# A change to a kernel

A Trainium2 kernel in Tile. Each change is traced through the code before it is run; then its result is given, and at the end why.

## The inputs

From the reference program:

~~~python
D_MODEL = 1024
BATCH = 1
SEQ = 512
DEPTH = 1
MLA_HEADS = 8
MLA_Q_LORA = 256
MLA_KV_LORA = 128
MLA_NOPE = 64
MLA_ROPE = 32
MLA_V = 64
MLA_QK = MLA_NOPE + MLA_ROPE
MLA_WIDTH = MLA_HEADS * MLA_V
ROPE_THETA = 10000.0
FOX_HEADS = 8
FOX_HEAD_DIM = 64
FOX_WIDTH = FOX_HEADS * FOX_HEAD_DIM
Q_BLOCK = 128
IN_SPLIT_SIZES = (MLA_Q_LORA, MLA_KV_LORA, MLA_ROPE, FOX_WIDTH, FOX_WIDTH, FOX_WIDTH, FOX_HEADS, D_MODEL, D_MODEL)
IN_COLS = MLA_Q_LORA + MLA_KV_LORA + MLA_ROPE + 3 * FOX_WIDTH + FOX_HEADS + 2 * D_MODEL
N_EXPERTS = 64
N_GROUPS = 8
TOPK_GROUPS = 4
TOP_K = 6
D_EXPERT = 256
D_SHARED = 256
ROUTED_SCALE = 2.5
EXPERT_BLOCK = 128
N_MOD = 6
NORM_EPS = 1e-6
NEG_INF = -1e30
HEAD_DIM = 64
H_NSA = 4
H_DIL = 6
H_SB = 6
DIL_PAIRS = ((128, 1), (512, 4), (2048, 16))
N_DIL_GROUPS = len(DIL_PAIRS)
H_PER_DIL = H_DIL // N_DIL_GROUPS
CMP_LEN = 32
CMP_STRIDE = 16
CMP_HIDDEN = 128
SEL_BLOCK = 64
SEL_TOPK = 16
WIN_NSA = 512
D_FF = 4 * D_MODEL
RMS_EPS = 1e-6
def setup_inputs(seed=0):
    out = dict(first_inputs(seed))
    for name, value in second_inputs(seed + 1).items():
        if name != "x":
            out[name + "_2"] = value
    return out
def setup_inputs(seed=0):
    import zlib
    import numpy as np
    out = dict(_drawn_inputs(seed))
    spreads = {}
    factors = {'g_mix_norm': 3.141,
     'g_q_lat': 8.0,
     'g_kv_lat': 6.682,
     'norm_mix_2': 4.624,
     'norm_mlp_2': 3.387,
     'qk_gain_nsa_2': 8.0,
     'qk_gain_dil_2': 8.0,
     'cmp_pe_2': 2.871}
    for name, (base, spread) in spreads.items():
        noise = np.random.default_rng([zlib.crc32(name.encode()), seed]).standard_normal(out[name].shape)
        drawn = base * np.exp(spread * noise) if base else spread * noise
        out[name] = jnp.asarray(drawn.astype(out[name].dtype))
    for name, factor in factors.items():
        out[name] = (out[name] * factor).astype(out[name].dtype)
    return out
~~~

## The kernel

This version passes the check below. Parts that the changes do not touch are left out, as marked.

~~~python
import math
from contextlib import ExitStack
from itertools import chain, islice
import numpy as np
import concourse.bass as bass
import concourse.tile as tile
from concourse import mybir
from concourse.bass import ds
from concourse._compat import with_exitstack
F32 = mybir.dt.float32
F32R = mybir.dt.float32r
BF = mybir.dt.bfloat16
# ... lines 13 to 15 left out
OP = mybir.AluOpType
AX = mybir.AxisListType
T, D, NCH = 512, 1024, 4
KC = D // 128
NEG = -1e30
EPS = 1e-6
def const_table():
# ... lines 23 to 39 left out
    for g, (w, r) in enumerate(((128, 1), (512, 4), (2048, 16))):
# ... lines 41 to 46 left out
        self.hi, self.lo = hi, lo
class Kern:
    def __init__(self, ctx, tc, I, out):
        self.ctx, self.tc, self.nc, self.I, self.out = ctx, tc, tc.nc, I, out
# ... lines 51 to 53 left out
        self.ps = ctx.enter_context(tc.tile_pool(name="ps", bufs=1, space=bass.MemoryType.PSUM))
    RAW, HALF = 2048, 1024
    NHI, NLO = 3, 3
    def raw(self, n):
        return self.rp.tile([128, self.RAW], F32, name="raw", bufs=self.nraw)[:, :n]
    def hilo(self, n):
        hi = self.wp.tile([128, self.HALF], F32R, name="whi", bufs=self.NHI)[:, :n]
        lo = self.wp.tile([128, self.HALF], F32R, name="wlo", bufs=self.NLO)[:, :n]
        return hi, lo
    def acc(self, name="acc"):
        return self.ps.tile([128, 512], F32, name=name, tag="acc", bufs=4)
    def sps(self, name="s"):
        return self.ps.tile([128, 512], F32, name=name, tag="s", bufs=2)
    def tps(self, name="t"):
        return self.ps.tile([128, 512], F32, name=name, tag="t", bufs=2)
    def split(self, src, hi, lo):
        self.nc.scalar.activation(hi, src, AF.Copy)
        return self.nc.vector.tensor_tensor(lo, src, hi.bitcast(F32), op=OP.subtract)
# ... lines 72 to 74 left out
    def pe(self, d):
        if self.chain is not None:
            if self.chain:
                self.order(self.chain[-1], d)
            self.chain = [d]
        return d
    def load_w(self, w, c0, n, k0=0, nk=KC):
        r = self.raw(nk * n).rearrange("p (k n) -> p k n", n=n)
        self.nc.sync.dma_start(r, w.rearrange("(k p) n -> p k n", p=128)[:, k0:k0 + nk, c0:c0 + n])
        return r
    def split_w(self, r, after=None):
        _, nk, n = r.shape
        hi, lo = self.hilo(nk * n)
        hi = hi.rearrange("p (k n) -> p k n", n=n)
        lo = lo.rearrange("p (k n) -> p k n", n=n)
        d = self.split(r, hi, lo)
        if after is not None:
            self.order(after, d)
        return Split(hi, lo)
    def mm3(self, out, lh, ll, rh, rl, start, stop):
        mm = self.nc.tensor.matmul
        mm(out, lh, rh, start=start, stop=False)
        mm(out, lh, rl, start=False, stop=False)
        mm(out, ll, rh, start=False, stop=stop)
    def stream(self, w, c0, n, nk=KC, k0=0):
        r = self.load_w(w, c0, n, k0, nk)
        h = min(nk, self.HALF // n)
        parts = [self.split_w(r[:, j:j + h]) for j in range(0, nk, h)]
        class B:
            def hi(_, k, s):
                return parts[k // h].hi[:, k % h, s]
            def lo(_, k, s):
                return parts[k // h].lo[:, k % h, s]
        return B()
    def proj(self, out, wb, s, act, nk=KC, ts=slice(None)):
        for k in range(nk):
            self.mm3(out[:, ts], wb.hi(k, s), wb.lo(k, s), act.hi[:, k, ts], act.lo[:, k, ts],
                     start=(k == 0), stop=(k == nk - 1))
    def proj_parts(self, out, wb, s, act):
        for k in range(KC):
            self.mm3(out, wb.hi(k, s), wb.lo(k, s), act.hi[:, k, :], act.lo[:, k, :], start=(k == 0), stop=(k == KC - 1))
# ... lines 116 to 119 left out
    def consts(self, between=()):
        between = iter(between)
        nc, keep, I = self.nc, self.keep, self.I
        self.cst = keep.tile([128, 8], F32, name="cst")
        nc.sync.dma_start(self.cst, I["cst"][:, :8])
        with self.tc.tile_pool(name="cs", bufs=1) as tp:
# ... lines 126 to 133 left out
            self.before = keep.tile([128, 128], BF, name="before")
# ... lines 135 to 144 left out
        at = 0
# ... lines 146 to 151 left out
        for _ in between:
# ... lines 153 to 161 left out
    def mod_load(self, half, k2):
        r = self.raw(2048).rearrange("p (k g n) -> p k g n", k=2, g=2)
# ... lines 164 to 168 left out
    def mod_first(self, pool, half, p):
        nc, I = self.nc, self.I
        if half == 0:
            self.condb = pool.tile([128, KC, 32], F32, name="condb")
            self.nc.scalar.activation(self.condb, self.cond[:, :, None].to_broadcast([128, KC, 32]), AF.Copy)
        for g in range(2):
            nc.tensor.matmul(p[32 * g:32 * g + 32], self.ones[0:1, 0:32], self.brow[:, 2 * g + half, :], start=True, stop=False)
        for k2 in range(4):
            r = self.modr.pop(0) if self.modr else list(self.mod_load(half, k2))[0]
            for u in range(2):
                k = 2 * k2 + u
                for g in range(2):
                    self.mod_last = nc.tensor.matmul(p[32 * g:32 * g + 32], self.condb[:, k, :], r[:, u, g, :],
                                                     start=False, stop=(k == KC - 1))
# ... lines 183 to 192 left out
        nc, I = self.nc, self.I
# ... lines 194 to 211 left out
    def rsqrt(self, y, ms, t):
# ... lines 213 to 215 left out
        for _ in range(3):
# ... lines 217 to 219 left out
    def rstd(self, srcs, st, scr, width=D, after=None):
        nc, n = self.nc, len(srcs)
        for j, src in enumerate(srcs):
# ... lines 223 to 229 left out
    def softmax_p(self, wk, s_ps, n):
# ... lines 231 to 233 left out
        P = wk.tile([128, 512], F32, name="P", tag="P", bufs=4)
# ... lines 235 to 246 left out
    def run(g):
        for _ in g:
            pass
    @staticmethod
    def mix(g, *fs):
        f = chain(*fs)
        for _ in g:
            next(f, None)
        Kern.run(f)
    def causal_pair(self, wk, qs, ks, vs, o):
        nc = self.nc
        PTs = []
        for hs in range(2):
            PT = wk.tile([128, 4, 512], F32, name="PT", tag="PT", bufs=2)
            PTs.append(PT)
            for i in range(NCH):
                n = (i + 1) * 128
                s = self.sps()
                nc.tensor.matmul(s[:, :n], qs[hs][:, i * 128:n], ks[hs][:, :n], start=True, stop=False)
# ... lines 266 to 292 left out
            kk = pool.tile([128, 512], F32, name="kk", tag="w2k", bufs=4)
# ... lines 294 to 308 left out
    def phase_a(self, ffn):
        nc, tc, I = self.nc, self.tc, self.I
# ... lines 311 to 313 left out
        hp = right.enter_context(tc.tile_pool(name="ah", bufs=1, side="right"))
        hT = Split(hp.tile([128, KC, T], F32R, name="hh", tag="hh"), hp.tile([128, KC, T], F32R, name="hl", tag="hl"))
# ... lines 316 to 324 left out
        def early():
            for k2 in range(2):
                for g, r in enumerate(self.mod_load(0, k2)):
# ... lines 328 to 350 left out
        def lat_w(j):
            if j not in lws:
                lws[j] = self.split_w(lraw[j // 2][:, 2 * (j % 2):2 * (j % 2) + 2])
# ... lines 354 to 360 left out
        def h_cols(half, p):
# ... lines 362 to 366 left out
            for j in range(4):
# ... lines 368 to 377 left out
                self.split(f, hT.hi[:, k, :], hT.lo[:, k, :])
# ... lines 379 to 382 left out
        def latents(half):
            for kk in range(4 * half, 4 * half + 4):
                wb, k = lat_w(kk // 2), kk % 2
                for c in range(NCH):
                    cc = slice(c * 128, (c + 1) * 128)
                    self.mm3(ps[c][:, :NL], hT.hi[:, kk, cc], hT.lo[:, kk, cc], wb.hi[:, k], wb.lo[:, k],
                             kk == 0, kk == KC - 1)
# ... lines 390 to 396 left out
        ps = [self.acc() for _ in range(NCH)]
# ... lines 398 to 403 left out
        def fox_qk(g, parts=(0, 1), bank=self.acc):
            for tl, base, row in [((fqt, 416, 64), (fkt, 928, 65))[j] for j in parts]:
                wb = self.stream(w, base + g * 256, 256)
                for j in range(2):
# ... lines 408 to 411 left out
                    yield from self.proj_parts(p, wb, slice(j * 128, (j + 1) * 128), hT)
# ... lines 413 to 417 left out
        lts = [unit("lat") for _ in range(2)]
        class Lat:
            def __getitem__(_, i):
# ... lines 421 to 423 left out
        for c in range(NCH):
            nc.scalar.activation(lat[:, c, 0:256], ps[c][:, 0:256], AF.Square, accum_out=ls[:, c:c + 1])
            nc.scalar.activation(lat[:, c, 256:384], ps[c][:, 256:384], AF.Square, accum_out=ls[:, 4 + c:5 + c])
# ... lines 427 to 432 left out
        for c in range(NCH):
            nc.vector.tensor_scalar(lat[:, c, 0:256], ps[c][:, 0:256], ls[:, 16 + c:17 + c], None, op0=OP.mult)
            nc.scalar.activation(lat[:, c, 256:384], ps[c][:, 256:384], AF.Copy, scale=ls[:, 20 + c:21 + c])
            nc.scalar.activation(lat[:, c, 384:416], ps[c][:, 384:416], AF.Copy)
            nc.vector.tensor_tensor(lf[:, c, :], ps[c][:, 416:424], bf, op=OP.add)
        for j, (o, jo, gn, gj) in enumerate(((qlat, 0, "g_q_lat", 0), (qlat, 1, "g_q_lat", 1), (kvlat, 0, "g_kv_lat", 0))):
# ... lines 439 to 497 left out
        hi, lo = self.hilo(1024)
# ... lines 499 to 505 left out
        for pr in range(4):
            g = pr // 2
            if pr % 2 == 0:
                px = self.sps("px")
                for k in range(2):
                    s = slice(768 + g * 128, 768 + (g + 1) * 128)
                    self.mm3(px, wqs[k].hi[:, s], wqs[k].lo[:, s], qlat.hi[:, k, :], qlat.lo[:, k, :], k == 0, k == 1)
# ... lines 513 to 515 left out
            for u in range(2):
# ... lines 517 to 519 left out
                for k in range(2):
                    s = slice(h * 96, (h + 1) * 96)
                    self.mm3(p[:96], wqs[k].hi[:, s], wqs[k].lo[:, s], qlat.hi[:, k, :], qlat.lo[:, k, :],
# ... lines 523 to 530 left out
            self.mm3(p, khv.hi[:, s], khv.lo[:, s], kvlat.hi[:, 0, :], kvlat.lo[:, 0, :], True, True)
# ... lines 532 to 538 left out
            if pr % 2:
                v_t.append(unit("vm").rearrange("p a (b n) -> p (a b) n", n=256))
                for c in range(NCH):
                    p = self.acc()
                    cc = slice(c * 128, (c + 1) * 128)
                    s = slice(512 + g * 256, 512 + (g + 1) * 256)
                    self.mm3(p[:, :256], kvlat.hi[:, 0, cc], kvlat.lo[:, 0, cc], khv.hi[:, s], khv.lo[:, s], True, True)
                    nc.scalar.activation(v_t[g][:, c, :], p[:, :256], AF.Copy)
        om = Split(ap.tile([128, 4, T], F32R, name="omh", tag="o0"), ap.tile([128, 4, T], F32R, name="oml", tag="o1"))
        of = Split(ap.tile([128, 4, T], F32R, name="ofh", tag="o2"), ap.tile([128, 4, T], F32R, name="ofl", tag="o3"))
# ... lines 549 to 554 left out
        def fox_v(g):
            wb = self.stream(w, 1440 + g * 256, 256)
            fv = unit("fv").rearrange("p a (b n) -> p (a b) n", n=256)
            fvt.append(fv)
            for c in range(NCH):
                p = self.acc()
                cc = slice(c * 128, (c + 1) * 128)
                for k in range(KC):
                    self.mm3(p[:, :256], hT.hi[:, k, cc], hT.lo[:, k, cc], wb.hi(k, ar), wb.lo(k, ar),
                             k == 0, k == KC - 1)
# ... lines 565 to 570 left out
        def gates(b):
            t = unit("gt")
            gt.append(t)
            wb = self.stream(w, 1960 + b * 256, 256)
            for j in range(2):
                p = self.acc()
                yield from self.proj_parts(p, wb, slice(j * 128, (j + 1) * 128), hT)
# ... lines 578 to 586 left out
        def mod_some(n):
            for _ in range(n):
# ... lines 589 to 599 left out
        mg = Split(hp.tile([128, KC, T], F32R, name="mgh", tag="hh"), hp.tile([128, KC, T], F32R, name="mgl", tag="hl"))
# ... lines 601 to 621 left out
        xr = self.xres
        with tc.tile_pool(name="wo", bufs=1, side="right") as wo:
            mgate = wo.tile([128, D], F32, name="mgate")
            for half in range(2):
                ps = [self.acc() for _ in range(4)]
                for kk in range(KC):
                    if kk % 2 == 0:
                        r = self.load_w(I["w_out"][0], 0, D, kk, 2)
                    if half == 0 and kk == 4:
                        self.rowcast(mgate, self.modd[0:1, :])
                        for i in range(NCH):
                            nc.sync.dma_start(xr[:, i, :], I["x"][0, i * 128:(i + 1) * 128, :])
# ... lines 634 to 639 left out
                    wb = self.split_w(r[:, kk % 2:kk % 2 + 1])
                    for c in range(2):
                        cc = slice((2 * half + c) * 128, (2 * half + c + 1) * 128)
                        for n in range(2):
                            s = slice(n * 512, (n + 1) * 512)
                            self.mm3(ps[2 * c + n], mg.hi[:, kk, cc], mg.lo[:, kk, cc], wb.hi[:, 0, s], wb.lo[:, 0, s],
                                     kk == 0, kk == KC - 1)
                for c in range(2):
                    for n in range(2):
                        s = slice(n * 512, (n + 1) * 512)
                        f = wo.tile([128, 512], F32, name="of", bufs=2)
                        nc.vector.tensor_tensor(f, ps[2 * c + n], mgate[:, s], op=OP.mult)
                        x = xr[:, 2 * half + c, s]
# ... lines 653 to 673 left out
    E = 64
# ... lines 675 to 686 left out
    def parts(self, p):
        a, out = 0, []
        for j, n in enumerate(self.kind(p)[0]):
# ... lines 690 to 692 left out
    def experts(self, p):
        share, ranks, _ = self.kind(p)
        return [j for j in range(len(share)) if ranks is None or ranks[j] is not None]
    def open_head(self):
# ... lines 697 to 700 left out
        hp = self.hp = self.hd.enter_context(self.tc.tile_pool(name="bh", bufs=1))
# ... lines 702 to 705 left out
        self.wro = hp.tile([128, KC, self.E], F32, name="wro")
        self.wsg = hp.tile([128, KC, 256], F32, name="wsg")
        self.wsu = hp.tile([128, KC, 256], F32, name="wsu")
        self.h2T = hp.tile([128, KC, T], F32, name="h2T")
# ... lines 710 to 713 left out
    def ffn_norm(self, half):
        nc, hp, hT = self.nc, self.hp, self.h2T
        xr = [self.xres[:, 2 * half + c, :] for c in range(2)]
# ... lines 717 to 719 left out
        rs = self.rstd(xr, st, lambda j: scr)
        for c in range(2):
            i = 2 * half + c
            h2 = np_.tile([128, D], F32, name="h2", bufs=2)
            nc.vector.scalar_tensor_tensor(h2, xr[c], rs[c], self.af, op0=OP.mult, op1=OP.mult)
            nc.vector.tensor_tensor(h2, h2, self.shf, op=OP.add)
            nc.sync.dma_start(self.h2d[i * 128:(i + 1) * 128, :], h2)
            for h in range(2):
# ... lines 728 to 733 left out
                if h:
                    nc.vector.tensor_copy(hT[sl], t4)
                else:
                    nc.scalar.activation(hT[sl], t4, AF.Copy)
# ... lines 738 to 757 left out
    def route(self, h):
        nc, hp, hT, E = self.nc, self.hp, self.h2T, self.E
        cs = slice(2 * h, 2 * h + 2)
        sco, M, cho, gs = (t[:, cs] for t in (self.sco, self.M, self.cho, self.gs))
        pl = self.sps("lg")
        for c in range(2):
            for k in range(KC):
                self.routed = nc.tensor.matmul(pl[:, c * E:(c + 1) * E], hT[:, k, (2 * h + c) * 128:(2 * h + c + 1) * 128], self.wro[:, k],
                                 start=(k == 0), stop=(k == KC - 1))
# ... lines 767 to 789 left out
        nc.vector.tensor_copy(self.Mb[:, cs], M)
# ... lines 791 to 796 left out
    def gu(self, h):
# ... lines 798 to 801 left out
        if t < self.NP + self.NX:
            return self.raw(2048)
        return self.spare()
    def last(self):
        return self.rp.tile([128, self.RAW], F32, name="raws")
# ... lines 807 to 812 left out
    def spare(self):
        return self.ep.tile([128, self.RAW], F32, name="rawl", bufs=self.NY)
    def load_gu(self, r, sel, e, h):
        r = r.rearrange("p (u k n) -> p u k n", u=2, k=4)
        for u, name in enumerate(("w_exp_gate", "w_exp_up")):
# ... lines 818 to 850 left out
    def slots_T(self, xg):
        nc, ep = self.nc, self.ep
        xT = ep.tile([128, KC, 128], F32, name="xT", bufs=2)
# ... lines 854 to 863 left out
    def expert_h(self, parts, xT, gate, name="hs"):
        nc, ep = self.nc, self.ep
        pg = self.acc()
        for kk in range(KC):
            for a, b, ws in parts:
                self.pe(nc.tensor.matmul(pg[a:b].rearrange("p (u n) -> p u n", u=2), xT[:, kk, a:b], ws[kk // 4][:, kk % 4], start=(kk == 0), stop=(kk == KC - 1)))
# ... lines 870 to 873 left out
    def hidden_T(self, hs):
# ... lines 875 to 878 left out
        hT = ep.tile([128, 2, 128], F32, name="hT")
        nc.scalar.activation(hT, t[:, :256].rearrange("p (j n) -> p j n", j=2), AF.Copy)
        return hT
    def expert_out(self, parts, hT, y=None):
        nc, ep = self.nc, self.ep
        y = y or Split(ep.tile([128, D], F32R, name="yh"), ep.tile([128, D], F32R, name="yl"))
        for h in range(2):
            p = self.acc()
            s = slice(h * 512, (h + 1) * 512)
            for j in range(2):
                for a, b, ws in parts:
                    self.pe(nc.tensor.matmul(p[a:b], hT[:, j, a:b], ws[2 + j][:, s], start=(j == 0), stop=(j == 1)))
# ... lines 891 to 898 left out
    def combine(self, done, cs=range(NCH)):
        nc, xr = self.nc, self.xres
        for c in cs:
            for h in range(2):
                p = self.acc()
                s = slice(h * 512, (h + 1) * 512)
                for i, (S, y) in enumerate(done):
                    l = S[:, c * 128:(c + 1) * 128]
                    self.pe(nc.tensor.matmul(p, l, y.hi[:, s], start=(i == 0), stop=False))
                    self.pe(nc.tensor.matmul(p, l, y.lo[:, s], start=False, stop=(i == len(done) - 1)))
                nc.vector.tensor_tensor(xr[:, c, s], xr[:, c, s], p, op=OP.add)
    def phase_b(self):
        nc, tc, I = self.nc, self.tc, self.I
        xr, hT, hp = self.xres, self.h2T, self.hp
        E, STAT, NB, NS, NF = self.E, self.STAT, self.NB, self.NS, self.NF
        bwx = ExitStack()
        self.rp, self.nraw = bwx.enter_context(tc.tile_pool(name="bw", bufs=1, side="right")), self.NX
        rt = bwx.enter_context(tc.tile_pool(name="rt", bufs=1, side="right"))
        wd = self.last().rearrange("p (k n) -> p k n", k=2)
        nc.sync.dma_start(wd, I["w_sh_down"][0].rearrange("(k p) n -> p k n", p=128))
        def load_fixed(p):
            es = self.FIXED[p]
            loads[p] = {j: [None] * 4 for j in range(len(es))}
            for h in range(2):
                for j, e in enumerate(es):
# ... lines 924 to 929 left out
        def shared(h):
            ts = slice(256 * h, 256 * h + 256)
            for t, name in ((self.wsg, "g"), (self.wsu, "u")):
                p = self.acc()
                for j in range(2):
                    for k in range(KC):
                        d = nc.tensor.matmul(p[:, j * 256:(j + 1) * 256], t[:, k, j * 128:(j + 1) * 128], hT[:, k, ts],
                                             start=(k == 0), stop=(k == KC - 1))
# ... lines 938 to 940 left out
                if name == "g":
                    nc.scalar.activation(hsT[:, :, ts], p, AF.Silu)
                else:
                    nc.vector.tensor_tensor(hsT[:, :, ts], hsT[:, :, ts], p, op=OP.mult)
        loads = {}
        load_fixed(0)
        hsT = rt.tile([128, 2, T], F32, name="hsT")
# ... lines 948 to 965 left out
        for n, _, ranks in self.KINDS:
            for j, a in enumerate(ranks or ()):
# ... lines 968 to 973 left out
        for c in range(NCH):
            o_ = pp[:, c * E:(c + 1) * E]
            for cc in range(c):
                nc.tensor.matmul(o_, self.onesb, Mb[:, cc, :], start=(cc == 0), stop=False)
# ... lines 978 to 1003 left out
        for j, src in enumerate((key, cnr)):
# ... lines 1005 to 1008 left out
        P = hp.tile([64, NS, NB], F32, name="P")
        nc.vector.tensor_scalar(P, self.ranks, cc_[:, 2:3], None, op0=OP.is_equal)
        for p, es in enumerate(self.FIXED):
            for i, e in enumerate(es):
# ... lines 1013 to 1028 left out
        for p, es in enumerate(self.FIXED):
# ... lines 1030 to 1035 left out
        for n, share, _ in self.KINDS:
            for i, a in enumerate(share):
# ... lines 1038 to 1053 left out
        slot, pgate = perm
# ... lines 1055 to 1078 left out
        nc.gpsimd.tensor_tensor(wd, wd, self.gff[:, None, :].to_broadcast([128, 2, D]), op=OP.mult)
        load_fixed(1)
        self.hd.close()
        ex = ExitStack()
        self.ep = ep = ex.enter_context(tc.tile_pool(name="be", bufs=1))
# ... lines 1084 to 1089 left out
        def tiles(p):
            ws, parts = loads.pop(p), self.parts(p)
            n = min(b - a for a, b, _ in parts)
            return [(o, o + n, ws.get(j, ws[0])) for a, b, j in parts for o in range(a, b, n)]
        ks = [list(range(p, p + n)) for p, n in zip(np.cumsum([0] + [k[0] for k in self.KINDS]).tolist(), [k[0] for k in self.KINDS])]
        seq = ks[0][:]
        for i, p in enumerate(ks[2] + ks[3] + ks[5]):
            seq.append(p)
            if i % 2 == 0 and 2 <= i <= 10:
                seq += [ks[1].pop(0), ks[4].pop(0)]
        assert sorted(seq) == list(range(NB))
        due, todo = {}, seq[STAT:]
        n = 2
        while todo:
            p = todo[0]
            q = next(e for e in np.cumsum([k[0] for k in self.KINDS]).tolist() if p < e)
            bs = list(range(p, min(p + n, q)))
            todo = [t for t in todo if t not in bs]
            due.setdefault(seq.index(p) - (7 if seq.index(p) > 9 else 4), []).append(bs)
            n = 3
        stream, ngu, ndn = [], self.NP + self.NX + self.NY, self.NHI + self.NLO + self.ND
        ug, ud = [], []
        for i, p in enumerate(seq):
            es = self.experts(p)
            for h in range(2):
                for j in es:
                    t = len(ug)
                    free = -1 if t < ngu else 2 * ug[t - ngu]
                    ug.append(i)
                    if i >= STAT:
                        stream.append((max(free, 2 * i - 4), free, 2 * i, len(stream), p, j, h))
            for j in es:
                for k in range(2):
                    t = len(ud)
                    free = -1 if t < ndn else 2 * ud[t - ndn] + 1
                    ud.append(i)
                    if i >= STAT:
                        stream.append((max(free, 2 * i - 3), free, 2 * i + 1, len(stream), p, j, 2 + k))
        last = {0: -1, 1: -1}
        for n, (at, *r) in enumerate(stream):
            last[r[-1] > 1] = at = max(at, last[r[-1] > 1])
            stream[n] = (at, *r)
        stream.sort()
        ids_of = {}
        def issue(now):
            while stream and stream[0][1] <= now:
                p, j, h = stream.pop(0)[-3:]
                if (p, j) not in ids_of:
                    ld, (e,) = nc.values_load_multi_w_load_instructions(
                        ids[0:1, j * NB + p:j * NB + p + 1], engines=[mybir.EngineType.SP], min_val=0, max_val=E - 1)
                    if len(ends) > 2:
                        self.order(ends[-3], ld[0])
                    ids_of[p, j] = e
                e, w = ids_of[p, j], loads.setdefault(p, {}).setdefault(j, [None] * 4)
                if h < 2:
                    w[h] = self.load_gu(self.gu(h), dyn, e, h)
# ... lines 1146 to 1152 stand in the diff
        for d in sorted(k for k in due if k < 0):
            for bs in due.pop(d):
# ... lines 1155 to 1163 stand in the diff
                    j = nc.values_load(late[0:1, ds(q, 1)], min_val=0, max_val=n2 - 1)
                    c4 = ep.tile([128, NCH], F32, name="c4")
                    p4 = ep.tile([128, NCH, 6], BF, name="p4")
                    lj = ep.tile([128, 1], F32, name="lj")
                    nc.vector.tensor_copy(lj, lim2[:, ds(j, 1)])
                    nc.vector.tensor_copy(c4, slot[:, :, ds(j, 1)].rearrange("p c o -> p (c o)"))
                    nc.vector.tensor_scalar(c4, c4, lj, None, op0=OP.subtract)
                    nc.vector.tensor_copy(p4, pay[:, :, ds(j, 1), :].rearrange("p c o f -> p (c o) f"))
                    ne = nc.values_load(cnt[0:1, ds(j, 1)], min_val=-T, max_val=T)
                    e = nc.values_load(ids[0:1, ds(j, 1)], min_val=0, max_val=E - 1)
                    for b in range(NCH):
                        with tc.If(ne > 128 * b):
                            if b:
                                nc.vector.tensor_scalar(c4, c4, -128.0, None, op0=OP.add)
                            o1 = ep.tile([128, 1], I32, name="o_tok")
                            o2 = ep.tile([128, 1], F32, name="o_tokf")
                            o3 = ep.tile([128, 1], F32, name="o_gate")
                            self.run(self.slot_info(ep, 1, [(0, 128, c4[:, :, None], lambda c, j: p4[:, c, :])], (o1, o2, o3)))
                            xg = xo[:, :D]
                            nc.gpsimd.memset(xg, 0.0)
                            self.gather(xg, o1)
                            xT = self.slots_T(xg)
                            w = [self.load_gu(go[h], dyn, e, h) for h in range(2)]
                            w += [self.load_down(od[:, k * D:(k + 1) * D], dyn, e, k) for k in range(2)]
                            parts = [(0, 128, w)]
                            hs = self.expert_h(parts, xT, o3, "ho")
                            self.combine([(self.pick(o2), self.expert_out(parts, self.hidden_T(hs)))])
        def up(xT, p):
            parts = tiles(p)
            return parts, self.expert_h(parts, xT, gate[:, p:p + 1])
        nxt = None
        self.chain = []
        for i, p in enumerate(seq):
            infos = [info(bs) for bs in due.get(i, [])]
            for g in infos[:1]:
                next(g)
            if nxt is None:
                nxt = up(xT, p)
            (parts, hs), nxt = nxt, None
            if i == NB - 2:
                self.combine(done)
                done = []
                self.chain = None
                overflow()
                self.chain = []
            issue(2 * i)
            if i + 3 < NB:
                q = seq[i + 3]
                self.gather(xgs[i % 3], tok[:, q:q + 1])
            if i + 1 < NB:
                xT = self.slots_T(xgs[(i + 1) % 3])
                if i + 1 >= NB - 1:
                    nxt = up(xT, seq[i + 1])
            y = None
            if i == NB - 1:
                y = self.hold.tile([128, self.RAW], F32, name="rawh", bufs=self.NP).bitcast(F32R)
                y = Split(y[:, :D], y[:, D:])
            if done and i < NB - 1:
                self.combine(done, range(0, 2))
            hT = self.hidden_T(hs)
            if done and i < NB - 1:
# ... lines 1225 to 1240 stand in the diff
        self.gains = g[:, :D], g[:, D:]
        self.rowcast(self.gains[0], I["g_final"].rearrange("(o d) -> o d", o=1))
# ... lines 1243 to 1249 stand in the diff
        gfin, gmix = self.gains
# ... lines 1251 to 1257 stand in the diff
                sq = sq2[:, (a + j) % 2 * D:][:, :D]
                d = nc.scalar.activation(sq, xs[j], AF.Square, accum_out=st[:, 0, j:j + 1])
                self.order(self.pin, d)
                nc.vector.scalar_tensor_tensor(sq, sq, 1.0, self.gff, op0=OP.mult, op1=OP.mult, accum_out=st[:, 1, j:j + 1])
            nc.vector.tensor_scalar(st[:, 0], st[:, 0], 1.0 / D, EPS, op0=OP.mult, op1=OP.add)
            nc.vector.reciprocal(st[:, 2], st[:, 0])
            nc.vector.scalar_tensor_tensor(st[:, 1], st[:, 1], 1.0 / D, st[:, 2], op0=OP.mult, op1=OP.mult)
            nc.vector.tensor_scalar(st[:, 1], st[:, 1], EPS, None, op0=OP.add)
            self.rsqrt(st[:, 4:6], st[:, 0:2], st[:, 2:4])
            nc.vector.tensor_tensor(st[:, 0], st[:, 4], st[:, 5], op=OP.mult)
            for j in range(G):
                i = a + j
                xn = xn2[:, i % 2 * D:][:, :D]
                self.fence = nc.vector.scalar_tensor_tensor(xn, xs[j], st[:, 0, j:j + 1], gmix, op0=OP.mult, op1=OP.mult)
                for h in range(2):
                    t = self.tps()
                    for k in range(4):
                        kk = 4 * h + k
                        nc.tensor.transpose(t[:, k * 128:(k + 1) * 128], xn[:, kk * 128:(kk + 1) * 128], self.ident)
                    sl = (slice(None), slice(4 * h, 4 * h + 4), slice(i * 128, (i + 1) * 128))
                    self.split(t.rearrange("p (k n) -> p k n", k=4), hT.hi[sl], hT.lo[sl])
            if a == 0:
                self.fence0 = self.fence
        for i in range(NCH):
            d = nc.vector.scalar_tensor_tensor(xr[:, i], xr[:, i], self.nst[:, 20 + i % 2 - 12 * (i < 2):][:, :1], gfin, op0=OP.mult, op1=OP.mult)
            self.order(self.fence, d)
        self.ex.close()
        self.early.close()
    def norm_chunk(self, pool, i, gname, hT, after=None):
        nc = self.nc
        g0 = self.col0[gname]
        x = self.xres[:, i, :]
        xn = pool.tile([128, D], F32, name="xn", tag="xn", bufs=2)
        st = pool.tile([128, 3], F32, name="nst", bufs=2)
        rs = self.rstd([x], st, lambda j: xn, after=after)[0]
        nc.vector.tensor_scalar(xn, x, rs, None, op0=OP.mult)
        for h in range(2):
            t = self.tps()
            for k in range(4):
                kk = 4 * h + k
                nc.tensor.transpose(t[:, k * 128:(k + 1) * 128], xn[:, kk * 128:(kk + 1) * 128], self.ident)
            f = pool.tile([128, 4, 128], F32, name="nf", tag="nf", bufs=2)
            nc.vector.tensor_tensor(f, t.rearrange("p (k n) -> p k n", k=4),
                                    self.cols[:, g0 + 4 * h:g0 + 4 * h + 4, None].to_broadcast([128, 4, 128]),
                                    op=OP.mult)
            sl = (slice(None), slice(4 * h, 4 * h + 4), slice(i * 128, (i + 1) * 128))
            self.split(f, hT.hi[sl], hT.lo[sl])
    def qk_norm(self, pool, p, gcol, dst):
        nc = self.nc
        n = p.shape[-1]
        sq = pool.tile([128, 512], F32, name="qsq", tag="w2k", bufs=3)[:, :n]
        nc.scalar.activation(sq, p, AF.Square)
        tot = self.tps()
        nc.tensor.matmul(tot[:, :n], self.bd, sq, start=True, stop=True)
# ... lines 1312 to 1324 left out
    def open_c(self):
# ... lines 1326 to 1328 left out
        self.chp = self.crx.enter_context(tc.tile_pool(name="chp", bufs=1, side="right"))
        hp = self.chp
        self.cT = Split(hp.tile([128, KC, T], F32R, name="c_hh", tag="hh"), hp.tile([128, KC, T], F32R, name="c_hl", tag="hl"))
        self.pin = nc.scalar.preload_act_table_set("natural_log_exp_and_others")
        self.order(self.act_last, self.pin)
    def phase_c(self):
        nc, tc, I = self.nc, self.tc, self.I
        ar = slice(0, None)
        xr, hp, hT = self.xres, self.chp, self.cT
# ... lines 1338 to 1343 left out
        def w2k(name, dt=F32):
            return ap.tile([128, 512], dt, name=name, tag="w2k", bufs=3)
        def unit(name):
            return ap.tile([128, 2, 512], F32, name=name, tag="u4", bufs=6)
        bd = self.bd = ap.tile([128, 128], F32, name="bd")
        nc.vector.memset(bd, 0.0)
        nc.vector.memset(bd[0:64, 0:64], 1.0)
        nc.vector.memset(bd[64:128, 64:128], 1.0)
        g = ap.tile([128, 6], F32, name="gains")
        for u in range(2):
            nc.sync.dma_start(g[u * 64:(u + 1) * 64, 0:4], I["qk_gain_nsa_2"][0].rearrange("n d -> d n"))
            nc.sync.dma_start(g[u * 64:(u + 1) * 64, 4:6], I["qk_gain_dil_2"][0].rearrange("n d -> d n"))
        gq = ap.tile([128, 2], F32, name="gq")
        nc.vector.tensor_scalar(gq[:, 0:1], g[:, 0:1], 0.125, None, op0=OP.mult)
        nc.vector.tensor_scalar(gq[:, 1:2], g[:, 4:5], 0.125, None, op0=OP.mult)
        gk = ap.tile([128, 1], F32, name="gk")
        nc.vector.tensor_copy(gk[0:64], g[0:64, 2:3])
        nc.vector.tensor_copy(gk[64:128], g[64:128, 3:4])
        mk = []
        for j in range(3):
            f = w2k("mkf")
            nc.sync.dma_start(f, cst[:, 13 + j, :])
            m = ap.tile([128, 512], BF, name=f"mk{j}")
            nc.vector.tensor_copy(m, f)
            mk.append(m)
        cm = ap.tile([128, 4, 31], F32, name="cm")
        nc.sync.dma_start(cm, I["cst"][:, 8 + 22 * 512:].rearrange("p (c n) -> p c n", c=4))
        cmb = ap.tile([128, 124], BF, name="cmb")
        nc.vector.tensor_scalar(cmb, cm.rearrange("p c n -> p (c n)"), -1.0, -NEG, op0=OP.add, op1=OP.mult)
        smask = ap.tile([128, 128], BF, name="smask")
        nc.vector.tensor_scalar(smask, self.before, -1.0, -NEG, op0=OP.add, op1=OP.mult)
        ntri = ap.tile([128, 128], F32R, name="ntri")
        nc.vector.tensor_scalar(ntri, self.before, -1.0, None, op0=OP.add)
        nones = ap.tile([128, 128], F32R, name="nones")
        nc.vector.tensor_scalar(nones, self.ones, -1.0, None, op0=OP.mult)
        def aug(t, rows):
            nc.sync.dma_start(t[64:66], rows)
        def nsa_q():
            qa = []
            wb = self.stream(w, 0, 256)
            for j in range(2):
                t = unit("qa")
                aug(t, cst[0:2, 6 + 2 * j:8 + 2 * j, :])
                p = self.acc()
                self.proj(p, wb, slice(j * 128, (j + 1) * 128), hT)
                self.qk_norm(ap, p, [gq[:, 0:1]] * 2, [t[0:64, u, :] for u in range(2)])
                qa.append(t)
            return qa
        def nsa_kv():
            N = 396
            kvt = ap.tile([128, 4, 128], F32, name="kvt")
            kvc, ksw = [ap.tile([128, 512], F32, name=n, tag="PTd", bufs=3).rearrange("p (c n) -> p c n", c=4)
                        for n in ("kvc", "ksw")]
# ... lines 1397 to 1410 stand in the diff
                nc.vector.tensor_copy(ksw[:, c].rearrange("p (s d) -> p s d", s=2), p4[:, 0])
                nc.scalar.activation(kvt[:, c, 0:128].rearrange("p (s d) -> p s d", s=2), p4[:, 1], AF.Copy)
                nc.vector.tensor_scalar(gt[:, c, :], ps[c][:, 384:396], -80.0, None, op0=OP.max)
            nc.scalar.activation(gt, gt, AF.Exp, scale=-1.0)
            nc.vector.tensor_scalar(gt, gt, 1.0, None, op0=OP.add)
            nc.vector.reciprocal(gt, gt)
            ks = unit("ks")
            for j in range(2):
                nc.sync.dma_start(ks[64:66, j, :], cst[0:2, 10, :])
            t = self.tps()
            for c in range(NCH):
                nc.tensor.transpose(t[:, c * 128:(c + 1) * 128], ksw[:, c], self.ident)
            self.qk_norm(ap, t, [gk, gk], [ks[0:64, u, :] for u in range(2)])
            return kvc, kvt, gt, ks
        def nsa_cmp(kvc):
            w1 = []
            for c in range(2):
                t = ap.tile([128, 16, 128], F32, name="w1", tag="PT", bufs=2)
                nc.sync.dma_start(t, I["cmp_w1_2"][0, c].rearrange("(a p) h -> p a h", p=128))
                w1.append(t)
            misc = ap.tile([128, 512], F32, name="misc", tag="P", bufs=4)
            w2 = misc[:, 0:128].rearrange("p (c d) -> p c d", c=2)
            nc.sync.dma_start(w2, I["cmp_w2_2"][0].rearrange("c h d -> h c d"))
            per = misc[0:32, 128:256]
            nc.sync.dma_start(per, I["cmp_pe_2"][0].rearrange("c (a l) d -> (c a) (l d)", l=2))
            t = self.tps()
            nc.tensor.transpose(t[:, :32], per, self.ident[:32, :32])
            pe = misc[:, 256:288].rearrange("p (c a) -> p c a", c=2)
            nc.vector.tensor_copy(pe, t[:, :32].rearrange("p (c a) -> p c a", c=2))
            t = self.tps()
            for c in range(NCH):
                nc.tensor.transpose(t[:, c * 128:(c + 1) * 128], kvc[:, c], self.ident)
            raws = [ap.tile([128, 512], F32, name="craw", tag="P", bufs=4).rearrange("p (a n) -> p a n", a=16)
                    for _ in range(2)]
            for c in range(2):
                raw = raws[c]
                nc.gpsimd.memset(raw[:, :, 31:], 0.0)
                for l in range(2):
                    rows = slice(l * 64, (l + 1) * 64)
                    for half in range(2):
                        a0 = 8 * half
                        src = t[c * 64:(c + 1) * 64, 16 * half:16 * half + 496].rearrange("p (n a l) -> p a n l", a=8, l=2)
                        nc.vector.tensor_tensor(raw[rows, a0:a0 + 8, :31], src[:, :, :, l],
                                                pe[rows, c, a0:a0 + 8, None].to_broadcast([64, 8, 31]), op=OP.add)
            yield
            ph = self.acc()
            for a in range(16):
                for c in range(2):
                    nc.tensor.matmul(ph[c * 32:(c + 1) * 32, :128], raws[c][:, a, :], w1[c][:, a, :], start=(a == 0), stop=(a == 15))
            yield
            hn, tg = misc[0:64, 288:416], ap.tile([64, 512], F32, name="tg", tag="P", bufs=4)[:, :128]
            nc.vector.tensor_copy(hn, ph[:64, :128])
            nc.scalar.activation(tg, ph[:64, :128], AF.Square)
            nc.vector.tensor_scalar(tg, tg, 0.044715, 1.0, op0=OP.mult, op1=OP.add)
# ... lines 1465 to 1489 left out
        def block_proj(c0, b, fin):
            wb = self.stream(w, c0 + 256 * b, 256)
            for j in range(2):
                p = self.acc()
                yield from self.proj_parts(p, wb, slice(j * 128, (j + 1) * 128), hT)
# ... lines 1495 to 1515 left out
        def v_proj(c0, name):
            vt = ap.tile([128, 4, 384], F32, name=name)
            ps = [self.acc() for _ in range(NCH)]
            for h in range(2):
                wb = self.stream(w, c0, 384, nk=4, k0=4 * h)
                for k in range(4):
                    kk = 4 * h + k
                    for c in range(NCH):
                        cc = slice(c * 128, (c + 1) * 128)
                        self.mm3(ps[c][:, :384], hT.hi[:, kk, cc], hT.lo[:, kk, cc], wb.hi(k, ar), wb.lo(k, ar),
                                 kk == 0, kk == KC - 1)
            for c in range(NCH):
                nc.scalar.activation(vt[:, c, :], ps[c][:, :384], AF.Copy)
            return vt
        def nsa_pair(pr, qt, ks, kvt, gt, kc, vc):
            po = self.acc("po")
            qs = [qt[:66, u, :] for u in range(2)]
            s = self.sps()
            for u in range(2):
                for i in range(NCH):
                    o = (4 * u + i) * 31
                    nc.tensor.matmul(s[:, o:o + 31], qs[u][:, i * 128:(i + 1) * 128], kc[:66, :31],
# ... lines 1538 to 1541 left out
            P = ap.tile([128, 512], F32, name="Pc", tag="P", bufs=4)
# ... lines 1543 to 1564 left out
            for src in range(2):
                PTs = []
                for u in range(2):
                    PT = ap.tile([128, 4, 512], F32, name="PT", tag="PT", bufs=2)
                    for i in range(NCH):
                        n = (i + 1) * 128
                        s = self.sps()
                        nc.tensor.matmul(s[:, :n], qs[u][:, i * 128:n], ks[:66, src, :n], start=True, stop=False)
# ... lines 1573 to 1584 left out
        def dil_all(vt):
            po = self.acc("po")
            for i in range(NCH):
# ... lines 1588 to 1590 left out
                for u in range(2):
                    st = hold[:, 3, 16 * u:16 * u + 16]
                    sts.append(st)
                    for gr in range(3):
# ... lines 1595 to 1601 left out
                        P = hold[:, gr, :] if u else ap.tile([128, 512], F32, name="P", tag="P", bufs=4)
# ... lines 1603 to 1613 left out
                for gr in range(3):
                    PTs = []
                    for u, st in enumerate(sts):
# ... lines 1617 to 1633 left out
        def sb_scores(pr):
# ... lines 1635 to 1641 left out
            for kb, start in blocks:
                for u, at in enumerate(ats):
# ... lines 1644 to 1648 left out
            for kb, _ in blocks:
# ... lines 1650 to 1669 left out
        def sb_sums(u, at, sp):
            mm = nc.tensor.matmul
            a = {}
            for kb, n in ((2, 256), (1, 512), (0, 512)):
# ... lines 1674 to 1680 left out
                for j, x in enumerate((sp[kb].hi, sp[kb].lo)):
# ... lines 1682 to 1707 left out
        for _ in range(7): next(q)
        next(cmp_)
        next(cmp_)
        for _ in range(10 - 7): next(q)
        kc, vc = next(cmp_)
        for _ in range(2): next(q)
# ... lines 1714 to 1719 left out
        for _ in range(4): next(q, None)
# ... lines 1721 to 1730 left out
        def out_half(pool, name, act, nkk, half, fin, k0=0):
            ps = [self.acc() for _ in range(4)]
            for kk in range(nkk):
                if kk % 2 == 0:
                    r = self.load_w(I[name][0], 0, D, k0 + kk, 2)
                wb = self.split_w(r[:, kk % 2:kk % 2 + 1])
                for c in range(2):
                    cc = slice((2 * half + c) * 128, (2 * half + c + 1) * 128)
                    for n in range(2):
                        s = slice(n * 512, (n + 1) * 512)
                        self.mm3(ps[2 * c + n], act.hi[:, kk, cc], act.lo[:, kk, cc], wb.hi[:, 0, s], wb.lo[:, 0, s],
                                 kk == 0, kk == nkk - 1)
            for c in range(2):
                i = 2 * half + c
                for n in range(2):
                    s = slice(n * 512, (n + 1) * 512)
                    nc.vector.tensor_tensor(xr[:, i, s], xr[:, i, s], ps[2 * c + n], op=OP.add)
                fin(i)
        mT = Split(hp.tile([128, KC, T], F32R, name="m_hh", tag="hh"), hp.tile([128, KC, T], F32R, name="m_hl", tag="hl"))
# ... lines 1750 to 1759 left out
        ps0 = [self.acc() for _ in range(2)]
# ... lines 1761 to 1770 left out
        for half in range(2):
            u = Split(up.tile([128, 16, T], F32R, name="uh", bufs=1), up.tile([128, 16, T], F32R, name="ul", bufs=1))
            for b in range(8):
                if half == 0 and b == 0:
                    up_first(slice(256, 512))
                else:
                    wb = self.stream(I["w_up_2"][0], half * 2048 + b * 256, 256)
                for j in range(2):
                    if half == 0 and b == 0:
                        p = ps0[j]
                    else:
                        p = self.acc()
                        self.proj(p, wb, slice(j * 128, (j + 1) * 128), mT)
# ... lines 1784 to 1787 left out
            for n in range(2):
                s = slice(n * 512, (n + 1) * 512)
                ps = [self.acc() for _ in range(NCH)]
                for q in range(4):
                    wb = self.stream(I["w_down_2"][0], n * 512, 512, nk=4, k0=half * 16 + q * 4)
                    for k in range(4):
                        kk = q * 4 + k
                        for c in range(NCH):
                            cc = slice(c * 128, (c + 1) * 128)
                            self.mm3(ps[c], u.hi[:, kk, cc], u.lo[:, kk, cc], wb.hi(k, ar), wb.lo(k, ar),
                                     kk == 0, kk == 15)
                for c in range(NCH):
                    nc.vector.tensor_tensor(xr[:, c, s], xr[:, c, s], ps[c], op=OP.add)
                    if half:
                        nc.sync.dma_start(self.out[0, c * 128:(c + 1) * 128, s], xr[:, c, s])
# ... lines 1803 to 1808 left out
def block_kernel(ctx, tc, I, out, phases="A"):
# ... lines 1810 to 1812 left out
    else:
# ... lines 1814 to 1816 left out
        if "B" in phases:
            with tc.tile_pool(name="xx", bufs=1, side="right") as xp:
# ... lines 1819 to 1846 left out
def kernel(**inputs):
# ... lines 1848 to 1851 left out
    arrays, I = {}, {}
    for name in _INS + ['cst']:
        a = _np.ascontiguousarray(inputs[name]) if name != 'cst' else const_table()
        arrays[f"in_{name}_dram"] = a
        I[name] = nc.dram_tensor(f"in_{name}_dram", a.shape, mybir.dt.from_np(a.dtype), kind="ExternalInput").ap()
# ... lines 1857 to 1861 left out
~~~

## The check

Each version is built for the chip and then run in the instruction-level simulator with its race detector on. The run must end, and the outputs must be finite and agree with the reference within bounds. A version can fail by a data race, a semaphore race, a deadlock, NaN or inf, wrong values, a read of memory that it has not written, or a refusal by the build. The simulator fills memory that was never written with NaN and refuses most reads of bytes that still belong to an earlier tile. Tile gives a tile its slot at its first write; tiles of one tag take their slots in the order in which the code first writes them, while other ready work may be reordered; a deadlock over slots is found when the kernel is built. The race detector takes semaphore waits and drains, with what follows from them, as order. Queue order serves between TensorE's matmuls and transposes, except in the row-tile case below; on another engine it does not order a compute instruction's write after an earlier compute instruction's read, whatever the distance. It also counts as data races, when nothing orders them, two engines on one PSUM bank and 32-partition quadrant, reads included; two matmuls from different row tiles of one tiling mode into one bank and quadrant; and two Pool instructions in which different Q7 cores both read or both write the same 16 partitions, the cores being counted from each operand's start partition. A wait on an engine's compute instruction covers its earlier compute instructions. Most reads of SBUF or PSUM bytes last written under another tensor's name are refused, padding included.

## Change 1, to the kernel above

~~~diff
--- before.py
+++ after.py
@@ -1146,7 +1146,7 @@
                 else:
                     w[h] = self.load_down(self.down(h - 2), dyn, e, h - 2)
                     ends.append(self.last_load)
-        down_at = {i: [c] for c, i in enumerate([i for i, p in enumerate(seq) if len(self.experts(p)) == 3][:NCH])}
+        down_at = {i: [c] for c, i in enumerate([i for i, p in enumerate(seq) if len(self.experts(p)) == 3][1:3])}
         ends, done = [], []
         fixed_down(1, 1)
         issue(-1)
@@ -1155,9 +1155,16 @@
                 self.run(info(bs))
         self.gather(xgs[2], tok[:, seq[2]:seq[2] + 1])
         xT = self.slots_T(xgs[0])
+        def shared_out(c):
+            for n in range(2):
+                pd = self.acc()
+                s = slice(n * 512, (n + 1) * 512)
+                for k in range(2):
+                    self.pe(nc.tensor.matmul(pd, hsT[:, k, c * 128:(c + 1) * 128], wd[:, k, s], start=(k == 0), stop=(k == 1)))
+                nc.vector.tensor_tensor(xr[:, c, s], xr[:, c, s], pd, op=OP.add)
         def overflow():
             xo = self.hold.tile([128, self.RAW], F32, name="rawh", bufs=self.NP)
-            go, od = [self.spare() for _ in range(2)], self.last()
+            go, od = [self.spare() for _ in range(2)], self.raw(2048)
             more = nc.values_load(late[0:1, n2:], min_val=0, max_val=n2)
             with tc.If(more > 0):
                 with tc.For_i(0, more) as q:
@@ -1225,16 +1232,15 @@
                 self.combine(done, range(2, NCH))
                 done = []
             for c in down_at.get(i, []):
-                for n in range(2):
-                    pd = self.acc()
-                    s = slice(n * 512, (n + 1) * 512)
-                    for k in range(2):
-                        self.pe(nc.tensor.matmul(pd, hsT[:, k, c * 128:(c + 1) * 128], wd[:, k, s], start=(k == 0), stop=(k == 1)))
-                    nc.vector.tensor_tensor(xr[:, c, s], xr[:, c, s], pd, op=OP.add)
+                shared_out(c)
             done.append((self.pick(tokf[:, p:p + 1]), self.expert_out(parts, hT, y)))
             for g in infos:
                 self.run(g)
             issue(2 * i + 1)
+        self.combine(done, range(0, 2))
+        for c in range(2, NCH):
+            shared_out(c)
+        self.combine(done, range(2, NCH))
         self.chain = None
         assert not stream
         g = self.hold.tile([128, self.RAW], F32, name="rawh", bufs=self.NP)
@@ -1243,7 +1249,7 @@
         self.rowcast(self.gains[1], I["norm_mix_2"])
         nc.gpsimd.tensor_tensor(self.gains[1], self.gains[0], self.gains[1], op=OP.mult)
         nc.gpsimd.tensor_tensor(self.gff, self.gains[0], self.gains[0], op=OP.mult)
-        self.done, self.ex = done, ex
+        self.ex = ex
         bwx.close()
     def tail(self):
         nc, xr, hT = self.nc, self.xres, self.cT
@@ -1251,7 +1257,6 @@
         G = 2
         sq2, xn2 = [self.hold.tile([128, self.RAW], F32, name="rawh", bufs=self.NP) for _ in range(2)]
         for a in range(0, NCH, G):
-            self.combine(self.done, range(a, a + G))
             st = self.nst[:, a * 6:(a + G) * 6].rearrange("p (s n) -> p s n", s=6)
             xs = [xr[:, a + j, :] for j in range(G)]
             for j in range(G):
@@ -1397,14 +1402,17 @@
             gt = ap.tile([128, 4, 12], F32, name="gt")
             raws = [self.load_w(w, 256, N, 4 * h, 4) for h in range(2)]
             ps = [self.acc() for _ in range(NCH)]
-            for q in range(4):
-                wb = self.split_w(raws[q // 2][:, 2 * (q % 2):2 * (q % 2) + 2], self.fence0 if q >= 0 else None)
-                for k in range(2):
-                    kk = 2 * q + k
-                    for c in range(NCH):
-                        cc = slice(c * 128, (c + 1) * 128)
-                        self.mm3(ps[c][:, :N], hT.hi[:, kk, cc], hT.lo[:, kk, cc], wb.hi[:, k], wb.lo[:, k],
-                                 kk == 0, kk == KC - 1)
+            wbs = {}
+            for cs, qs in ((range(0, 2), range(0, 3)), (range(2, NCH), range(0, 3)), (range(NCH), range(3, 4))):
+                for q in qs:
+                    if q not in wbs:
+                        wbs[q] = self.split_w(raws[q // 2][:, 2 * (q % 2):2 * (q % 2) + 2], self.fence0)
+                    for k in range(2):
+                        kk = 2 * q + k
+                        for c in cs:
+                            cc = slice(c * 128, (c + 1) * 128)
+                            self.mm3(ps[c][:, :N], hT.hi[:, kk, cc], hT.lo[:, kk, cc], wbs[q].hi[:, k], wbs[q].lo[:, k],
+                                     kk == 0, kk == KC - 1)
             for c in range(NCH):
                 nc.scalar.activation(kvc[:, c], ps[c][:, 0:128], AF.Copy)
                 p4 = ps[c][:, 128:384].rearrange("p (s v d) -> p v s d", s=2, v=2)
~~~

### Trace

1. The hunks in order.
 - `down_at`: the slice `[:NCH]` becomes `[1:3]`, so the dict holds two seq indices, mapped to c=0 and c=1.
 - `shared_out(c)`: a new closure over `hsT`, `wd`, `xr`, with PSUM tag "acc". In `overflow`, `od` moves from `self.last()` (tag "raws") to `self.raw(2048)` (tag "raw", `bufs=self.nraw`).
 - Main loop: the inline shared-down body becomes the call. After the loop come `combine(done, range(0, 2))`, `shared_out(2)`, `shared_out(3)` and `combine(done, range(2, NCH))`.
 - `self.done` is dropped and `self.ex` kept.
 - `tail`: its `combine` is removed.
 - `nsa_kv`: the loops are reordered over chunk ranges and q ranges, with a dict `wbs`; tags "whi" and "wlo", four "acc" banks.

2. Is each chunk given the shared expert exactly once? `enumerate([...][1:3])` yields c=0 at the second three-expert position and c=1 at the third. The old `[:NCH]` had to supply four positions for c=0..3, so positions 1 and 2 exist. Chunks 2 and 3 come from `for c in range(2, NCH)` after the loop. The count is 0, 1, 2, 3, once each. `shared_out` has the same body as the removed lines: n=0 and 1 take columns 0:512 and 512:1024, and k=0,1 give start and stop. Nothing is lost or doubled.

3. Are `wd` and `hsT` still held when read after the loop? `wd = self.last()...` is the "raws" tile in a pool entered with `bufs=1`, and `last()` gives no other `bufs`. The old `overflow` took a second "raws" tile at i=NB-2. Had that remained, its first write (inside the `For_i`) would have needed `wd` released, while chunks 2 and 3 read `wd` only later: a cycle over one slot. The new `od = self.raw(2048)` takes another tag, so that cycle does not form. `hsT` is in `rt`. Both pools close at `bwx.close()`, which follows the last `combine`. The scaling `nc.gpsimd.tensor_tensor(wd, wd, self.gff...)` stands before the loop, and the later write to `self.gff` comes after every use of `wd`. The data are scaled once and live.

4. Can the "raw" slot for `od` become free? Its writer is `load_down(od[:, k * D:(k + 1) * D], ...)` in the overflow loop. Expert tiles of this tag are gate/up weights from `gu`. At i=NB-2, `up(xT, p)` for that pass is written before `overflow()`, so its gate/up reads precede it. The reads left for later are those of pass NB-1, since `nxt = up(xT, seq[i + 1])` stands after `overflow()`. The question is whether pass NB-1 can hold all NX "raw" slots. Its gate/up loads number two per expert, and the prefetch covers `ngu = NP + NX + NY` tiles over several tags. Lines 798 to 801 and the values of NX, NP and NY are left out, so this cannot be counted. It remains the open point; no printed line shows all slots held.

5. Is the shape right for `od`? `raw(2048)` returns a [128, 2048] F32 view, and k=0,1 slice columns 0:1024 and 1024:2048. `RAW` is 2048 for both helpers, so each slice has the size it had. The tag already exists, so no space is added.

6. What does `done` contain after the loop? At i=NB-2 it is combined and emptied before `overflow`, then pass NB-2 is appended with y from tags "yh" and "yl". At i=NB-1 both `if done and i < NB-1` tests are false, so `done` grows to two, the second y lying in `rawh`. The two combines cover chunks 0,1 and 2,3 with `start=(i == 0)` and stop at i=1. `ep` is closed only in `tail` by `self.ex.close()`, after these reads. The single "yh" buffer is not asked for twice, since NB-1 passes its own `y`. In `tail`, `xr` is complete before the Square activations, by Tile's dependencies on `xr`.

7. What of the PE chain? `self.chain` is a list until after the new combines, so `pe` orders each new matmul after the previous one. Every predecessor precedes it in program order, so no backward edge arises. Each pd or p takes an "acc" bank and is drained by one VectorE add before the bank returns; four banks rotate. Each add has one PSUM input and one SBUF input, both at partition 0, so it is legal for VectorE. TensorE and VectorE touch a bank in sequence through Tile's semaphores.

8. Do later `rawh` tiles disturb the last y? The tile `g` and the two tiles in `tail` take slots of that tag. The reads of y now end earlier than in the old code, where `tail` read it after those allocations. Pressure drops.

9. `nsa_kv` trips. First group: chunks 0,1 with q=0,1,2, so `wbs[0..2]` fill three hi and three lo buffers; `NHI, NLO = 3, 3`. Second group: chunks 2,3 with q=0,1,2, reusing the dict and creating no tile. Third: all chunks with q=3, a fourth split. Its slot is that of `wbs[0]`, whose last reader is chunk 3, kk=1 in the second group, earlier in the code. If the second group had come after q=3 the slots would deadlock; here they do not. Size 2*396=792 fits HALF=1024.

10. Accumulation: for c=0 the kk order is 0..5, then 6,7; the same for c=2. Start falls at kk=0 and stop at kk=7. The four groups are open together, but each `ps[c]` is a [128,512] F32 tile of its own bank. The Trainium skill's PSUM page has `first_mm` clear bits only in its own 2 KiB bank, so no group loses its partial sum. First writes run ps[0], ps[1], ps[2], ps[3], in allocation order. q=2 reads `raws[1][:, 0:2]` and q=3 `raws[1][:, 2:4]`, as before.

11. Does the fence make a cycle? `self.order(after, d)` binds the split's VectorE subtract to `self.fence0`, set in `tail` at a==0. The old condition `q >= 0` was always true, so the edge is unchanged. The q=3 split also waits for matmuls on chunks 2,3, which need `hT` from `tail`'s a=2 pass; that pass does not depend on the q=3 split. All edges run forward.

12. Weighing: the sums are the same terms in another order, so only fp32 rounding moves. No unordered access appears and no unwritten byte is read. The riskiest new access is the late read of `wd` across the overflow loop, closed by `od = self.raw(2048)`; behind it stands the uncounted "raw" slot of step 4, whose failure would be a build deadlock. The forecast is a pass.

Verdict before the run: it passes the check (chance of passing: 83 in 100).

### Result

The version passed the check. It also gave the right result on a Trainium2 chip.

## Why change 1 passed

A near version deadlocked:

~~~text
DeadlockException: Deadlock detected!
Tile raws_8873 (needed by I-8888, BassTileConditionalBlock from kernel.py::1169) is waiting for a slot of tag 'raws' (without tag= or offset=, a tile's tag is its name) of pool 'bw' (bufs=1); all of that tag's slots are held by raws_3712.
If the tiles on a line above must be live at the same time, raise bufs= for their tag or give some of them another tag.
  line 1866, in kernel: with tile.TileContext(nc) as tc:
~~~

From that version to this one:

~~~diff
--- before.py
+++ after.py
@@ -1165,5 +1165,5 @@
         def overflow():
             xo = self.hold.tile([128, self.RAW], F32, name="rawh", bufs=self.NP)
-            go, od = [self.spare() for _ in range(2)], self.last()
+            go, od = [self.spare() for _ in range(2)], self.raw(2048)
             more = nc.values_load(late[0:1, n2:], min_val=0, max_val=n2)
             with tc.If(more > 0):
~~~

The easiest place to break was the one slot of tag "raws" in pool `bw`. `wd = self.last()...` holds it, and the change moves reads of `wd` past the overflow block: after the loop, `for c in range(2, NCH)` calls `shared_out(c)`, which reads `wd[:, k, s]`. In the earlier kernel all four shared chunks came through `down_at`, and `overflow` could take a second "raws" tile.

The near version kept `od` as `self.last()`. Its message says tile raws_8873, needed by a `BassTileConditionalBlock`, waits for a slot of tag 'raws' with `bufs=1`, all held by raws_3712. That holder is likely `wd`, the tile the code takes from `last()` first. It could not be released before the late `shared_out` reads. Those follow the conditional in code order and, likely through the `xr` updates, depend on it.

`od = self.raw(2048)` asks tag "raw" instead, so `wd` keeps its slot to its last read, and the build found a slot for `od`. The rule, that tiles of one tag share `bufs` slots, is in the message and in the code's `bufs` arguments.

The sums remain whole: chunks 0 and 1 get the shared expert in the loop, 2 and 3 after it, and the last two `done` entries are combined into all four chunks.

The trace in hindsight. Step 3 decided it: it named the cycle over the "raws" slot and the line that avoids it, which the near version's run bears out. Step 4 rested on left-out lines (the values of NX, NP and NY and the body of `gu`) and left open whether a "raw" slot comes free for `od`; the pass settles that for the build. Step 10's four "acc" banks and step 9's three hi and three lo buffers recount correctly, and the pass agrees with both.

To carry over. When reads of a long-lived tile move past a block that allocates from the same tag, compare that tag's `bufs` with the tiles then live, and check that the block's scratch takes a slot whose holders are read out before it.
